# A change to a kernel

A Trainium2 kernel in raw Bass. Each change is traced through the code before it is run; then its result is given, and at the end why.

## The inputs

From the reference program:

~~~python
D_MODEL = 1024
BATCH = 1
SEQ = 256
DEPTH = 2
D_FF = 2816
FFN_RES_SCALE = 0.5
RMS_EPS = 1e-6
PLE_DIM = 256
QBLK = 128
A_HEADS = 8
A_KV_HEADS = 2
A_GROUP = A_HEADS // A_KV_HEADS
A_HEAD_DIM = 64
WINDOW = 128
B_HEADS = 8
B_Q_LORA = 256
B_KV_LORA = 128
B_NOPE_DIM = 64
B_ROPE_DIM = 32
B_V_DIM = 64
ROPE_THETA = 10000.0
C_HEADS = 16
C_HEAD_DIM = 64
FORGET_BIAS_CENTER = 3.0
N_EVEN = (DEPTH + 1) // 2
N_ODD = DEPTH // 2
EVEN_IN_SPLITS = (A_HEADS * A_HEAD_DIM, A_KV_HEADS * A_HEAD_DIM, A_KV_HEADS * A_HEAD_DIM, B_Q_LORA, B_KV_LORA, B_ROPE_DIM)
EVEN_IN_DIM = A_HEADS * A_HEAD_DIM + 2 * A_KV_HEADS * A_HEAD_DIM + B_Q_LORA + B_KV_LORA + B_ROPE_DIM
EVEN_MIX_DIM = A_HEADS * A_HEAD_DIM + B_HEADS * B_V_DIM
ODD_MIX_DIM = C_HEADS * C_HEAD_DIM
ODD_IN_DIM = 3 * ODD_MIX_DIM + C_HEADS
DEPTH_2 = 1
N_MEM = 256
EPS = 1e-6
NEG = -1e30
MOBA_HEADS = 8
MOBA_HD = 64
MOBA_WIDTH = MOBA_HEADS * MOBA_HD
MOBA_BLOCK = 256
MOBA_TOPK = 3
Q_CHUNK = 128
GMLP_GROUPS = 8
def setup_inputs(seed=0):
    out = dict(first_inputs(seed))
    for name, value in second_inputs(seed + 1).items():
        if name != "x":
            out[name + "_2"] = value
    return out
def setup_inputs(seed=0):
    import zlib
    import numpy as np
    out = dict(_drawn_inputs(seed))
    spreads = {}
    factors = {'ple_norm': 2.811,
     'ev_sinks': 3.7,
     'ev_cq_norm': 4.412,
     'ev_ckv_norm': 3.123,
     'norm_mix_g_2': 4.866,
     'gmlp_norm_g_2': 8.0,
     'norm_xa_g_2': 8.0,
     'norm_mem_g_2': 8.0,
     'norm_ffn_g_2': 30.88,
     'final_g_2': 31.968}
    for name, (base, spread) in spreads.items():
        noise = np.random.default_rng([zlib.crc32(name.encode()), seed]).standard_normal(out[name].shape)
        drawn = base * np.exp(spread * noise) if base else spread * noise
        out[name] = __import__('jax').numpy.asarray(drawn.astype(out[name].dtype))
    for name, factor in factors.items():
        out[name] = (out[name] * factor).astype(out[name].dtype)
    return out
~~~

## The kernel

This version passes the check below. Parts that the changes do not touch are left out, as marked.

~~~python
from contextlib import ExitStack
import concourse.bass as bass
from concourse import mybir
import numpy as np
F32 = mybir.dt.float32
F32R = mybir.dt.float32r
U32 = mybir.dt.uint32
BF16 = mybir.dt.bfloat16
F16 = mybir.dt.float16
ACT = mybir.ActivationFunctionType
ALU = mybir.AluOpType
AX = mybir.AxisListType.X
P = 128
T, D = 256, 1024
NT, KC = T // P, D // P
BLK, UB = 512, 4
FF, FC = 2816, 256
NFC = FF // FC
# ... lines 19 to 27 left out
HEADS_P, NKEYS, TOPK = 8, 128, 16
# ... lines 29 to 33 left out
RING = 3
# ... lines 35 to 41 left out
def stream_plan():
    ffn = NFC * 3
    plan = []
    for l in range(DEPTH):
        plan.append((f"ffa{l}", ffn))
        if l == 0:
            plan += [("ev_in", 6), ("uq", 1), ("ukv", 1), ("ev_out", units(D, D))]
        else:
            plan += [("od_in", units(D, 3 * D)), ("od_out", units(D, D))]
        plan += [(f"ffb{l}", ffn), (f"ple_proj{l}", 1), (f"ple_gate{l}", units(D, D))]
    plan += [("in2", units(D, 4608)), ("moba", units(512, D)), ("gmlp", units(512, D)),
             ("xkv", units(D, D)), ("out2", units(D, D)), ("xq", units(D, 512)), ("xo", units(512, D)),
             ("peer_q", units(D, 2048)), ("peer", NKEYS // EC * 4)]
# ... lines 55 to 92 left out
class Signal:
    def __init__(self, sem):
        self.sem, self.count, self.value, self.counted = sem, 0, {}, False
    def mark(self, *name):
        self.count += 1
        self.value[name] = self.count
        return self.sem, 1
    def also(self, *name):
        self.value[name] = self.count
# ... lines 102 to 110 left out
def build(nc, a, stop=None):
    with ExitStack() as ctx:
# ... lines 113 to 116 left out
        pe_done, act_done = Signal(sem("pe_done")), Signal(sem("act_done"))
        dve_done, pool_done = Signal(sem("dve_done")), Signal(sem("pool_done"))
        unit_loaded = [sem(f"unit_loaded{i}") for i in range(RING)]
        consts_loaded, more_consts_loaded, gains_loaded = sem("consts_loaded"), sem("more_consts_loaded"), sem("gains_loaded")
        x_loaded, x_begun = [sem(f"x_loaded{i}") for i in range(2)], sem("x_begun")
# ... lines 122 to 129 left out
        raw = sb("raw", [RING, UB, BLK])
        w_hi, w_lo = sb("w_hi", [RING, UB, BLK], F32R), sb("w_lo", [RING, UB, BLK], F32R)
        h = sb("h", [NT, D])
        x_both, a_both = sb("x_both", [KC, 2, T], F32R), sb("a_both", [EC, 2, T], F32R)
        x_hi, x_lo = x_both[:, :, 0, :], x_both[:, :, 1, :]
# ... lines 135 to 145 left out
        banks = ctx.enter_context(nc.psum_tensor("banks", [P, 8, BLK], F32))
        bank = [banks[:, b, :] for b in range(8)]
        ACC, BACK = (0, 1, 2, 3), 6
        def gu(c):
            return (0, 1) if c == 1 else (4, 5)
# ... lines 151 to 161 left out
        def gain(name, k):
            return gains[:, GAINS[name][0] + k:GAINS[name][0] + k + 1]
        def rstd(t, col=0):
            return small[:, col + 4 + t:col + 5 + t]
        def h_tile(t):
# ... lines 167 to 172 left out
        def f32(ap):
            return ap.bitcast(F32)
# ... lines 175 to 178 left out
        first, at = {}, 0
# ... lines 180 to 195 left out
        def load_unit(sp, u):
            if u - RING in plain:
                sp.wait_ge(*pe_done["used", u - RING])
            elif u >= RING:
                sp.wait_ge(*dve_done["w_lo", u - RING])
            size = P * UB * BLK
            sp.dma_start(raw[:, u % RING, :, :].rearrange("p b n -> p (b n)"),
                         a["w"][stored[u] * size:(stored[u] + 1) * size].rearrange("(p n) -> p n", p=P)).then_inc(unit_loaded[u % RING], 16)
        def split_hi(act, u):
            if u < N_UNITS and u not in plain:
                act.wait_ge(unit_loaded[u % RING], 16 * (u // RING + 1))
                if u >= RING:
                    act.wait_ge(*pe_done["used", u - RING])
                act.activation(w_hi[:, u % RING, :, :], raw[:, u % RING, :, :], ACT.Copy).then_inc(*act_done.mark("w_hi", u))
        def split_lo(e, u):
            if u < N_UNITS and u not in plain:
                e.wait_ge(*act_done["w_hi", u])
                e.tensor_tensor(w_lo[:, u % RING, :, :], raw[:, u % RING, :, :], f32(w_hi[:, u % RING, :, :]),
                                ALU.subtract).then_inc(*dve_done.mark("w_lo", u))
# ... lines 215 to 221 left out
        def split_hi_chunk(act, u, b):
            act.wait_ge(chunk_loaded[u][b], 16)
            act.activation(w_hi[:, u, b, :], raw[:, u, b, :], ACT.Copy).then_inc(*act_done.mark("w_hi", u, b))
            if b == UB - 1:
                act_done.also("w_hi", u)
        def split_lo_chunk(dve, u, b):
            dve.wait_ge(*act_done["w_hi", u, b])
            dve.tensor_tensor(w_lo[:, u, b, :], raw[:, u, b, :], f32(w_hi[:, u, b, :]),
                              ALU.subtract).then_inc(*dve_done.mark("w_lo", u, b))
            if b == UB - 1:
                dve_done.also("w_lo", u)
        def take(pe, u):
            pe.wait_ge(*act_done["w_hi", u])
            pe.wait_ge(*dve_done["w_lo", u])
            return u % RING
        def product(pe, out, s, b, width, hi, lo, start, stop):
            pe.matmul(out, hi, w_hi[:, s, b, 0:width], start=start, stop=False)
            pe.matmul(out, hi, w_lo[:, s, b, 0:width], start=False, stop=False)
            return pe.matmul(out, lo, w_hi[:, s, b, 0:width], start=False, stop=stop)
        def transpose_to(pe, out, src):
            return pe.transpose(out, src, ident[0:src.shape[0], 0:src.shape[0]])
        def wait_h(e, prev, half):
            if prev is None:
                e.wait_ge(x_loaded[half], 16)
            else:
                e.wait_ge(*dve_done["h", prev, half])
        def tensor_lift(pe, key, src, k0, chunks, b):
# ... lines 249 to 252 left out
            last.then_inc(*pe_done.mark("lift", key, k0))
        def scalar_lift(act, key, k0, chunks, b, gain_of, hi):
            act.wait_ge(*pe_done["lift", key, k0])
            for k in range(k0, min(k0 + 2, chunks)):
                act.activation(hi[:, k, :], bank[b][:, (k - k0) * T:(k - k0 + 1) * T], ACT.Copy,
                               scale=gain_of(k) if gain_of else 1.0).then_inc(*act_done.mark("lift_hi", key, k))
            act_done.also("lift_hi", key, k0)
        def vector_lift(dve, key, k0, chunks, b, gain_of, hi, lo):
            dve.wait_ge(*act_done["lift_hi", key, k0])
            for k in range(k0, min(k0 + 2, chunks)):
                part = bank[b][:, (k - k0) * T:(k - k0 + 1) * T]
                if gain_of:
                    dve.scalar_tensor_tensor(lo[:, k, :], part, gain_of(k), f32(hi[:, k, :]), ALU.mult,
                                             ALU.subtract).then_inc(*dve_done.mark("lift_lo", key, k))
                else:
                    dve.tensor_tensor(lo[:, k, :], part, f32(hi[:, k, :]),
                                      ALU.subtract).then_inc(*dve_done.mark("lift_lo", key, k))
            dve_done.also("lift_lo", key, k0)
        def wait_lift(pe, key, k):
            if k % 2 == 0:
                pe.wait_ge(*act_done["lift_hi", key, k])
                pe.wait_ge(*dve_done["lift_lo", key, k])
        def first_lift(k):
            return bank[(6, 7, 0, 1)[k]][:, 0:T]
        def tensor_first(pe, part):
            pe.wait_ge((x_begun, x_loaded[0])[part], 16)
            for k in (2 * part, 2 * part + 1):
# ... lines 280 to 336 stand in the diff
                    act.wait_ge(*act_done["square", key, t - 1])
                act.activation(junk[:, 0:width], src(t), ACT.Square,
                               accum_out=small[:, col + t:col + t + 1]).then_inc(*act_done.mark("square", key, t))
        def vector_mean(dve, key, width, col):
            dve.wait_ge(*act_done["square", key, 1])
            dve.tensor_scalar(small[:, col + 2:col + 4], small[:, col:col + 2], 1.0 / width, EPS,
# ... lines 343 to 347 left out
        def tensor_normed(pe, key, prev, part, banks=(6, 7, 2, 3)):
            wait_h(pe, prev, part)
            for i in (0, 1):
                tensor_lift(pe, key, h_chunk, 4 * part + 2 * i, KC, banks[2 * part + i])
        def scalar_normed(act, key, part, name, prev, banks=(6, 7, 2, 3), meanwhile=None):
            for i in (0, 1):
                scalar_lift(act, key, 4 * part + 2 * i, KC, banks[2 * part + i], lambda k: gain(name, k), x_hi)
            if part:
                wait_h(act, prev, 1)
                scalar_squares(act, key, h_tile, D, 0)
# ... lines 358 to 360 left out
        def vector_normed(dve, key, part, name, banks=(6, 7, 2, 3)):
            for i in (0, 1):
                vector_lift(dve, key, 4 * part + 2 * i, KC, banks[2 * part + i], lambda k: gain(name, k), x_hi, x_lo)
            if part:
                vector_mean(dve, key, D, 0)
# ... lines 366 to 368 left out
        def x_at(first=0):
            return (lambda k: x_hi[:, first + k, :]), (lambda k: x_lo[:, first + k, :])
        def a_at(first=0):
            return (lambda k: a_hi[:, first + k, :]), (lambda k: a_lo[:, first + k, :])
        def mixed_at():
            return ((lambda k: a_hi[:, k, :] if k < 4 else x_hi[:, k, :]),
                    (lambda k: a_lo[:, k, :] if k < 4 else x_lo[:, k, :]))
        def tensor_plain_unit(pe, u, operand, ks, pair, width, base, name):
            pe.wait_ge(unit_loaded[u % RING], 16 * (u // RING + 1))
            for t in range(NT):
                for k in ks:
                    last = pe.matmul(bank[pair[t]][:, 0:width], operand(k)[:, t * P:(t + 1) * P],
                                     raw[:, u % RING, base + k - ks[0], 0:width], start=k == ks[0], stop=k == ks[-1])
                last.then_inc(*pe_done.mark("block", *name, t))
            pe_done.also("used", u)
        def tensor_unit(pe, u, operand, chunks, ks, pair, width, base=0, ready=None, between=None, name=None):
            hi, lo = operand
            s = u % RING
            for t in range(NT):
                if t == 1 and between:
                    between()
                for k in ks:
                    if ready and t == 0:
                        ready(k)
                    last = product(pe, bank[pair[t]][:, 0:width], s, base + k - ks[0], width, hi(k)[:, t * P:(t + 1) * P],
                                   lo(k)[:, t * P:(t + 1) * P], k == 0, k == chunks - 1)
                last.then_inc(*pe_done.mark("unit", u, t))
                if name:
                    pe_done.also("block", *name, t)
            pe_done.also("used", u)
        def tensor_to_h(pe, stage, u0, operand, chunks, ready, hand, begun=False):
            for n in range(2):
                pair = ((6, 7) if begun else (4, 5), (0, 1))[n]
                for i, k0 in enumerate(range(0, chunks, UB)):
# ... lines 403 to 407 left out
                    take(pe, u)
                    tensor_unit(pe, u, operand, chunks, range(k0, k0 + UB), pair, BLK, ready=ready if n == 0 else None,
                                between=hand if n and chunks == UB else None,
                                name=(stage, n) if k0 + UB == chunks else None)
        def tensor_begun_rest(pe, stage, u, att, t, c):
            if t == 0 and c == 0:
                take(pe, u)
            pe.wait_ge(*dve_done["o_lo", att, UB * t + c])
            last = product(pe, bank[6 + t][:, :], u % RING, c, BLK, x_hi[:, 4 + c, t * P:(t + 1) * P],
                           x_lo[:, 4 + c, t * P:(t + 1) * P], False, c == UB - 1)
            if c == UB - 1:
                last.then_inc(*pe_done.mark("block", stage, 0, t))
                if t:
                    pe_done.also("used", u)
        def tensor_begin(pe, u, att, i):
            t, k = i // UB, i % UB
            if not i:
                take(pe, u)
            pe.wait_ge(*dve_done["o_lo", att, i])
            last = product(pe, bank[6 + t][:, :], u % RING, k, BLK, a_hi[:, k, t * P:(t + 1) * P], a_lo[:, k, t * P:(t + 1) * P],
# ... lines 428 to 430 left out
            if i == NT * UB - 1:
                pe_done.also("used", u)
# ... lines 433 to 438 left out
        def vector_to_h(dve, stage, n, begun=False):
            pair = ((6, 7) if begun else (4, 5), (0, 1))[n]
            for t in range(NT):
                dve.wait_ge(*pe_done["block", stage, n, t])
                cols = h[:, t, n * BLK:(n + 1) * BLK]
                dve.tensor_tensor(cols, bank[pair[t]][:, :], cols, ALU.add).then_inc(*dve_done.mark("h", stage, n, t))
            dve_done.also("h", stage, n)
        def ffn_up(n, c):
            return first[n] + (2 * c if c < 2 else 3 * c - 2)
# ... lines 448 to 454 stand in the diff
                if t == 1 and between:
                    between()
                for k in range(UB):
                    kk = i * UB + k
                    if ready and t == 0:
                        ready(kk)
                    last = product(pe, bank[gu(c)[t]][:, :], s, k, BLK, x_hi[:, kk, t * P:(t + 1) * P],
                                   x_lo[:, kk, t * P:(t + 1) * P], kk == 0, kk == KC - 1)
                last.then_inc(*pe_done.mark("unit", u, t))
                if i == 1:
                    pe_done.also("up", key, c, t)
            pe_done.also("used", u)
        def tensor_down_half(pe, key, c, half):
            s = ffn_down(key, c) % RING
# ... lines 469 to 474 left out
        def take_down(pe, key, c):
            take(pe, ffn_down(key, c))
# ... lines 477 to 494 left out
        def vector_back(dve, key, c, quarters):
# ... lines 496 to 498 left out
                    dve.wait_ge(*dve_done["mid", key, c, 1])
                rows = slice(q * BLOCK, (q + 1) * BLOCK)
                src = mid[rows, :, b * FC:(b + 1) * FC].rearrange("p t (f o j) -> p t f o j", f=2, j=BLOCK)
                for o in range(P // BLOCK):
                    dst = turned[o * BLOCK:(o + 1) * BLOCK, b, :, :].rearrange("p f (t o i) -> p t f o i", t=NT, i=BLOCK)
                    last = dve.transpose(dst[:, :, :, q, :], src[:, :, :, o, :])
# ... lines 505 to 513 stand in the diff
                tensor_up_half(pe, n, 1, 0, first[n] + 1)
# ... lines 515 to 522 stand in the diff
                    pe.wait_ge(*dve_done["mid", n, 0 if c == 2 else c - 1, t])
                tensor_up_half(pe, n, c, 0, ffn_up(n, c), free=free)
                tensor_up_half(pe, n, c, 1, ffn_up(n, c) + 1)
                take_down(pe, n, c - 2)
                for half in range(2):
                    tensor_down_half(pe, n, c - 2, half)
                pe_done.also("used", ffn_down(n, c - 2))
            tensor_back(pe, n, NFC - 1)
            for half in range(2):
                for c in (NFC - 2, NFC - 1):
# ... lines 533 to 535 left out
                    if half == 1:
                        pe_done.also("used", ffn_down(n, c))
                    if half == 1 and c == NFC - 2:
                        hand()
        def scalar_ffn(act, n, prev, hand):
            def silu(c):
                for t in range(NT):
                    act.wait_ge(*pe_done["up", n, c, t])
                    act.activation(gated[:, 2 * (c % 2) + t, :], bank[gu(c)[t]][:, 0:FC], ACT.Silu,
                                   scale=rstd(t)).then_inc(*act_done.mark("silu", n, c, t))
            def hi(c):
                b = c % 2
                act.wait_ge(*(pe_done if turned_by_tensor(c) else dve_done)["back", n, c])
                if c >= 2:
                    act.wait_ge(*pe_done["down", n, c - 2, 1])
                act.activation(a_hi[:, 2 * b:2 * b + 2, :], back_at(c),
                               ACT.Copy).then_inc(*act_done.mark("a_hi", n, c))
# ... lines 553 to 560 stand in the diff
            if n not in CROSSED:
                silu(0)
            for c in range(1, NFC):
                split_hi(act, ffn_up(n, c) + LEAD)
                if n in CROSSED and c == 1:
                    silu(0)
                split_hi(act, ffn_up(n, c) + 1 + LEAD)
# ... lines 568 to 575 left out
        def vector_ffn(dve, n, prev, hand):
            def both(c):
                for t in range(NT):
                    dve.wait_ge(*act_done["silu", n, c, t])
                    dve.scalar_tensor_tensor(mid[:, t, c % 2 * FC:(c % 2 + 1) * FC], bank[gu(c)[t]][:, FC:2 * FC], rstd(t),
                                             gated[:, 2 * (c % 2) + t, :], ALU.mult,
                                             ALU.mult).then_inc(*dve_done.mark("mid", n, c, t))
            def lo(c):
                b = c % 2
                dve.wait_ge(*act_done["a_hi", n, c])
                dve.tensor_tensor(a_lo[:, 2 * b:2 * b + 2, :], back_at(c), f32(a_hi[:, 2 * b:2 * b + 2, :]),
                                  ALU.subtract).then_inc(*dve_done.mark("a_lo", n, c))
# ... lines 588 to 595 stand in the diff
            if n not in CROSSED:
                both(0)
            for c in range(1, NFC):
                if n not in CROSSED or c > 1:
                    vector_back(dve, n, c - 1, (0, 1))
                split_lo(dve, ffn_up(n, c) + LEAD)
# ... lines 602 to 616 left out
        def vector_acc_to_h(dve, stage, key, c, scale, half):
# ... lines 618 to 622 left out
            dve_done.also("h", stage, half)
        ple_in, ple_gate = view(14848, 2, T), view(15360, NT, D)
        PLE_BANKS, PROJ_BANKS, GATE_BANKS = (6, 7, 1, 3), ((4, 5), (0, 2)), ((6, 7), (1, 3))
        def tensor_ple(pe, l, prev, hand):
            key, g0, p0 = f"ple{l}", first[f"ple_gate{l}"], first[f"ple_proj{l}"]
            take(pe, p0)
# ... lines 629 to 634 left out
            for n in range(2):
                for i in range(2):
# ... lines 637 to 639 left out
                    take(pe, u)
                    tensor_unit(pe, u, x_at(), KC, range(4 * i, 4 * i + 4), GATE_BANKS[n], BLK,
                                ready=(lambda k: wait_lift(pe, key, k)) if n == 0 else None, name=(key, n) if i else None)
        def scalar_ple_start(act, l, prev):
            act.wait_ge(p_loaded, 16 * (l + 1))
            act.wait_ge(*pe_done["used", ffn_down(f"ffb{l}", NFC - 2)])
            act.activation(a_hi[:, 2:4, :], ple_in, ACT.Copy).then_inc(*act_done.mark("ple_a_hi", l))
# ... lines 647 to 663 left out
        def vector_ple_start(dve, l):
            dve.wait_ge(*act_done["ple_a_hi", l])
            dve.tensor_tensor(a_lo[:, 2:4, :], ple_in, f32(a_hi[:, 2:4, :]),
                              ALU.subtract).then_inc(*dve_done.mark("ple_a_lo", l))
            vector_normed(dve, f"ple{l}", 0, f"ple{l}", PLE_BANKS)
        def vector_ple(dve, l, hand):
            key, g0, p0 = f"ple{l}", first[f"ple_gate{l}"], first[f"ple_proj{l}"]
            def adds(n):
# ... lines 672 to 680 left out
                dve_done.also("h", key, n)
# ... lines 682 to 702 left out
        def turned_out(e, by, key, i, places, b, scale):
            e.wait_ge(*pe_done["turn", key, i])
            for r0, r1, c0, c1, place in places:
                if by == 0:
                    last = e.activation(place, bank[b][r0:r1, c0:c1], ACT.Copy, scale=scale)
# ... lines 708 to 718 left out
        def scale_out(e, t, psum, place, col=0):
            if t == 0:
                return e.activation(place, psum, ACT.Copy, scale=rstd(t, col))
# ... lines 722 to 732 left out
        class Attention:
# ... lines 734 to 812 left out
            def scalar_out(self, act, r):
                act.wait_ge(*pe_done["values", self.key, r])
                for hi, lo, psum in self.outs(r):
                    last = act.activation(hi, psum, ACT.Copy)
                last.then_inc(*act_done.mark("o_hi", self.key, r))
            def scalar_weights(self, act, r):
                m = 2 * len(self.keys(self.steps[r][0]))
                act.wait_ge(*pe_done["weights", self.key, r])
                act.activation(ext[:, r % 2, 0:m * P], bank[2 + r % 2][:, 0:m * P],
                               ACT.Copy).then_inc(*act_done.mark("weights", self.key, r))
# ... lines 823 to 833 left out
            def vector_step(self, dve, s):
# ... lines 835 to 866 left out
                if self.at(s) and sink is not None:
                    dve.wait_ge(*dve_done["low", key, s])
                    dve.tensor_tensor(self.col(3, s), self.col(1, s), sink[:, h0:h0 + 2],
                                      ALU.subtract).then_inc(*dve_done.mark("gap", key, s))
# ... lines 871 to 879 left out
            def vector_out(self, dve, r):
                dve.wait_ge(*act_done["o_hi", self.key, r])
                for hi, lo, psum in self.outs(r):
                    last = dve.tensor_tensor(lo, psum, f32(hi), ALU.subtract)
# ... lines 884 to 897 left out
        def rotate(dve, key, x1, x2, cos, sin, t1, t2):
# ... lines 899 to 905 left out
            dve.tensor_tensor(x1, x1, t2, ALU.subtract).then_inc(*dve_done.mark("rot5", key))
# ... lines 907 to 937 left out
        def tensor_even(pe, prev, hand):
            e0, uq, ukv, o0 = first["ev_in"], first["uq"], first["ukv"], first["ev_out"]
            for at, n in enumerate((2, 1, 0)):
                pair, width = PIN_BANKS[n], EV_WIDTHS[n]
                for i in range(2):
# ... lines 943 to 952 left out
                    take(pe, u)
                    tensor_unit(pe, u, x_at(), KC, range(4 * i, 4 * i + 4), pair, width,
                                ready=(lambda k: wait_lift(pe, "mix0", k)) if n == 2 else None,
                                between=(lambda: tensor_normed(pe, "mix0", prev, 1)) if n == 2 and i == 0 else None,
                                name=("ev", n) if i else None)
            pe.wait_ge(*act_done["lift_hi", "cq", 0])
# ... lines 959 to 964 left out
            pe.wait_ge(*act_done["lift_hi", "ckv", 0])
# ... lines 966 to 1027 left out
        def scalar_even(act, prev, hand):
# ... lines 1029 to 1033 left out
            act.activation(ident_bf, ident, ACT.Copy)
            act.activation(causal_bf, const("causal")[:, P:T], ACT.Copy)
            act.wait_ge(alibi_loaded, 16)
            act.activation(one_j.bitcast(BF16), one_i, ACT.Copy).then_inc(*act_done.mark("masks"))
# ... lines 1038 to 1047 left out
            scalar_lift(act, "cq", 0, 2, 0, lambda k: gain("cq", k), latents)
            scalar_lift(act, "ckv", 0, 1, 1, lambda k: gain("ckv", k), latents[:, 2:3, :])
# ... lines 1050 to 1117 left out
        def pool_even(pool):
            pool.wait_ge(*dve_done["mid", "ffa0", 3, 1])
# ... lines 1120 to 1153 left out
        def tensor_odd(pe, prev, hand):
            o0 = first["od_in"]
            def unit(i):
                n, k0, u = i // 2, 4 * (i % 2), o0 + crossed(i)
                take(pe, u)
# ... lines 1159 to 1161 left out
                tensor_unit(pe, u, x_at(), KC, range(k0, k0 + 4), PAIRS_C[n], BLK,
                            ready=(lambda k: wait_lift(pe, "mix1", k)) if n == 0 else None,
# ... lines 1164 to 1170 left out
            for k in range(KC):
                last = pe.matmul(bank[0][0:2 * HEADS_C, 0:T], f_both[:, k, :, :].rearrange("p s h -> p (s h)"), x_hi[:, k, :],
                                 start=k == 0, stop=k == KC - 1)
                if k < KC - 1:
                    pe.matmul(bank[0][0:HEADS_C, 0:T], f_hi[:, k, :], x_lo[:, k, :], start=False, stop=False)
                if k == KC - 2:
                    pe.matmul(bank[0][0:HEADS_C, 0:T], f_hi[:, KC - 1, :], x_lo[:, KC - 1, :], start=False, stop=False)
# ... lines 1178 to 1233 left out
        def scalar_odd(act, prev, hand):
            o0 = first["od_in"]
            act.wait_ge(wf_loaded, 16)
            act.activation(f_hi[:, :, :], f_raw, ACT.Copy).then_inc(*act_done.mark("f_hi"))
# ... lines 1238 to 1269 left out
        def vector_odd(dve, hand):
            o0 = first["od_in"]
            dve.wait_ge(*act_done["f_hi"])
            dve.tensor_tensor(f_lo[:, :, :], f_raw, f32(f_hi[:, :, :]), ALU.subtract).then_inc(*dve_done.mark("f_lo"))
# ... lines 1274 to 1294 left out
            dve.tensor_tensor(lf, z, lf, ALU.subtract).then_inc(*dve_done.mark("forget", "logf"))
# ... lines 1296 to 1365 left out
        def tensor_moba_lift(pe, prev, part):
            wait_h(pe, prev, part)
# ... lines 1368 to 1383 left out
        def tensor_moba(pe, prev, hand):
            m0, mo, gm, kv, o2 = (first[n] for n in ("in2", "moba", "gmlp", "xkv", "out2"))
            def unit(i):
# ... lines 1387 to 1392 left out
                tensor_unit(pe, u, x_at(), KC, range(k0, k0 + 4), PAIRS_M[n], BLK,
                            ready=(lambda k: wait_lift(pe, "mix2", k)) if n == 0 else None,
# ... lines 1395 to 1440 left out
            def memory_half(n, u, meanwhile=None):
                for i in range(2):
                    take(pe, u + i)
                    tensor_unit(pe, u + i, x_at(), KC, range(4 * i, 4 * i + 4), ((4, 5), (0, 1))[n], BLK,
                                ready=(lambda k: wait_lift(pe, "mem", k)) if n == 0 else None, name=("mem", n) if i else None)
# ... lines 1446 to 1449 left out
            for n in range(2):
# ... lines 1451 to 1454 left out
                tensor_unit(pe, kv + n, a_at(), 4, range(4), MB_BANKS[n], BLK,
                            ready=(lambda k: wait_lift(pe, "uz", k)) if n == 0 else None, name=("mb", n))
            def lift_gates(part):
                pe.wait_ge(*dve_done["weighed", "mb", part])
# ... lines 1459 to 1462 left out
            for n in range(2):
                for i in range(2):
# ... lines 1465 to 1473 left out
                    tensor_unit(pe, u, x_at(), KC, range(4 * i, 4 * i + 4), ((4, 5), (0, 1))[n], BLK,
                                ready=(lambda k: wait_lift(pe, "gates", k)) if n == 0 else None,
# ... lines 1476 to 1678 left out
        def tensor_cross(pe, prev, hand):
# ... lines 1680 to 1687 left out
            def out_part(t, ks):
                for k in ks:
                    last = product(pe, bank[6 + t][:, :], xo % RING, k, BLK, a_hi[:, k, t * P:(t + 1) * P],
                                   a_lo[:, k, t * P:(t + 1) * P], k == 0, k == UB - 1)
                return last
            take(pe, q0)
# ... lines 1694 to 1698 left out
            take(pe, q0 + 1)
            queries(1, 0, range(4, 8)).then_inc(*pe_done.mark("block", "xq", 0, 0))
            queries(0, 1, range(2, 4)).then_inc(*pe_done.mark("used", q0))
# ... lines 1702 to 1707 left out
            pe_done.also("used", q0 + 1)
# ... lines 1709 to 1717 left out
            take(pe, xo)
# ... lines 1719 to 1729 left out
            pe_done.also("used", xo)
# ... lines 1731 to 1734 left out
        def scalar_cross(act, prev, hand):
# ... lines 1736 to 1746 left out
            act.activation(place, psum, ACT.Copy, scale=DX ** -0.5).then_inc(*act_done.mark("turned", "qx", 1))
# ... lines 1748 to 1820 left out
        second_hi = (x_hi[:, EC:KC, :], x_hi[:, 0:EC, :], a_hi[:, :, :])
        second_lo = (x_lo[:, EC:KC, :], x_lo[:, 0:EC, :], a_lo[:, :, :])
        scaled_h = shaped(one_i, NT, D)
        wide_hi, wide_lo = (x_hi[:, 0:EC, :], a_hi[:, :, :]), (x_lo[:, 0:EC, :], a_lo[:, :, :])
# ... lines 1825 to 1844 left out
        def tensor_scores(pe, n):
            pe.wait_ge(*act_done["turned", ("peer", n), 2])
            pe.wait_ge(keys_loaded, 16)
            for t in range(NT):
                if n:
                    pe.wait_ge(*act_done["scores", n - 1, t])
                if n in (1, 2):
                    pe.wait_ge(*dve_done["lift_lo", ("scaled", 2 - n), 2])
# ... lines 1853 to 1859 left out
        def scalar_scores(act, n):
            for t in range(NT):
                act.wait_ge(*pe_done["scores", n, t])
                l0 = t * 16 + PER * n
                act.activation(scores[:, l0:l0 + PER, :], bank[2 + t][:, :].rearrange("p (a b) -> p a b", a=PER),
                               ACT.Copy).then_inc(*act_done.mark("scores", n, t))
# ... lines 1866 to 1902 left out
        def vector_ranks(dve):
            dve.wait_ge(*dve_done["found", ("pairs", N_BLK - 1), True])
            dve.tensor_tensor(buf["expv"], value, value[:, :, 0:1].broadcast_to([P, n_pairs, TOPK]),
                              ALU.subtract).then_inc(*dve_done.mark("routed", "less"))
# ... lines 1907 to 1940 left out
        def vector_gather(dve, side, to):
# ... lines 1942 to 1948 left out
            dve_done.also("routed", to)
        def vector_rest(dve):
            dve.wait_ge(*act_done["routed", "weight"])
            dve.scalar_tensor_tensor(routed[:, 3, :], bank[0][:, 0:T], ROUTE_SCALE, routed[:, 2, :], ALU.mult,
                                     ALU.subtract).then_inc(*dve_done.mark("rest"))
        def scalar_by_rank(act, side):
            act.wait_ge(*dve_done["routed", "where"])
            act.activation(by_rank[side], keys_of[:, :, side, :].unsqueeze(3).broadcast_to([P, n_pairs, TOPK, TOPK]),
                           ACT.Copy).then_inc(*act_done.mark("routed", "ranked", side))
# ... lines 1958 to 1993 left out
        def scalar_table(act, o):
# ... lines 1995 to 1997 left out
            for i in range(2):
                act.activation(oct_table[:, o % N_STAGES, :, 4 * i:4 * i + 4, :].rearrange("p q t j -> p t q j"),
                               bank[((0, 1), (2, 3))[o % 2][i]][:, :].rearrange("p (t q j) -> p t q j", t=4, q=N_PIECES),
                               ACT.Copy, scale=1.0 / ROUTE_SCALE).then_inc(*act_done.mark("table", o))
# ... lines 2002 to 2018 left out
        def scalar_scaled(act):
            for t in range(NT):
                act.activation(scaled_h[:, t, :], h_tile(t), ACT.Copy, scale=rstd(t)).then_inc(*act_done.mark("scaled_h"))
# ... lines 2022 to 2028 left out
        def scalar_scaled_lift(act, half):
            for i in range(2):
                scalar_lift(act, ("scaled", half), 2 * i, EC, 2 + i, lambda k: gain("ffn", EC * half + k), wide_hi[half])
        def vector_scaled_lift(dve, half):
            for i in range(2):
                vector_lift(dve, ("scaled", half), 2 * i, EC, 2 + i, lambda k: gain("ffn", EC * half + k), wide_hi[half],
                            wide_lo[half])
        def tensor_experts(pe, c, half):
            n = N_BLK + c
            u = q0 + up_slot(c) + half
            s = take(pe, u)
            if c == 0:
                for part in range(2):
                    pe.wait_ge(*act_done["lift_hi", ("scaled", part), 2])
                    pe.wait_ge(*dve_done["lift_lo", ("scaled", part), 2])
# ... lines 2044 to 2048 left out
            for f in range(2):
                out = bank[PAIRS_P[half][f]]
                for k in range(KC):
                    both, hi = wide_both[k // EC][:, k % EC, :, :].rearrange("p s t -> p (s t)"), wide_hi[k // EC][:, k % EC, :]
                    at = k % 2 * 2 * P + f * P
                    if k:
                        pe.matmul(out[:, 0:T], w_lo[:, s, k // 2, at:at + P], hi, start=False, stop=False)
                    last = pe.matmul(out[:, :], w_hi[:, s, k // 2, at:at + P], both, start=k == 0, stop=k == KC - 1)
                    if not k:
                        pe.matmul(out[:, 0:T], w_lo[:, s, k // 2, at:at + P], hi, start=False, stop=False)
            last.then_inc(*pe_done.mark("block", "wide", n, half))
            pe_done.also("used", u)
        def evacuate(act, n):
            for t in range(NT):
                act.wait_ge(*pe_done["block", "wide", n, t])
                act.activation(qn[:, t, n * BLK:(n + 1) * BLK], bank[PAIRS_P[n % 2][t]][:, :], ACT.Copy,
# ... lines 2065 to 2067 left out
        def wide_part(half, part):
            b = PAIRS_P[half][0]
            return banks[:, b:b + 2, part * T:(part + 1) * T]
        def scalar_low(act, c, half):
# ... lines 2072 to 2074 left out
            act.activation(wide_stage(c, half), wide_part(half, 1), ACT.Copy).then_inc(*act_done.mark("low_out", c, half))
# ... lines 2076 to 2103 left out
        def scalar_second(act, c):
            if c >= 3:
                act.wait_ge(*pe_done["used", q0 + down_slot(c - 3) + 1])
            for b in range(2):
                act.wait_ge(*dve_done["weighed", c, b])
                act.activation(second_hi[c % 3][:, 2 * b:2 * b + 2, :], gated[:, 2 * b:2 * b + 2, :],
                               ACT.Copy).then_inc(*act_done.mark("second_hi_part", c, b))
            act_done.also("second_hi", c)
        def vector_second(dve, c):
            for b in range(2):
                dve.wait_ge(*act_done["second_hi_part", c, b])
                dve.tensor_tensor(second_lo[c % 3][:, 2 * b:2 * b + 2, :], gated[:, 2 * b:2 * b + 2, :],
                                  f32(second_hi[c % 3][:, 2 * b:2 * b + 2, :]),
                                  ALU.subtract).then_inc(*dve_done.mark("second_lo", c))
        def tensor_last(pe):
            c, u = N_CHUNKS - 1, q0 + down_slot(N_CHUNKS - 1)
            take(pe, u)
            pe.wait_ge(*act_done["second_hi", c])
            pe.wait_ge(*dve_done["second_lo", c])
            take(pe, u + 1)
            for t in range(NT):
                for half in range(2):
                    for f in range(EC):
                        last = product(pe, bank[2 * t + half][:, :], (u + f // 2) % RING, 2 * (f % 2) + half, BLK,
# ... lines 2128 to 2130 left out
        def tensor_second(pe, c, i):
            u = q0 + down_slot(c) + i
            s = take(pe, u)
# ... lines 2134 to 2146 left out
            pe_done.also("used", u)
        def tensor_peer(pe, prev):
            for s in range(N_SLOTS):
# ... lines 2150 to 2158 left out
                else:
                    take(pe, q0 + s)
                    if n >= 2 and not k0:
                        pe.wait_ge(*act_done["evacuated", n - 2, 1])
                    tensor_unit(pe, q0 + s, x_at(), KC, range(k0, k0 + UB), PAIRS_P[n % 2], BLK,
                                ready=(lambda k: wait_lift(pe, "ffn", k)) if n == 0 else None,
# ... lines 2165 to 2176 left out
        def scalar_peer(act, prev):
            for s in range(N_SLOTS):
# ... lines 2179 to 2200 left out
                if s == 32:
                    act.wait_ge(*pe_done["routed", "expv"])
                    act.activation(routed[:, 2, :], bank[0][:, 0:T], ACT.Copy, scale=ROUTE_SCALE).then_inc(*act_done.mark("routed", "weight"))
                if s == 37:
                    act.wait_ge(*pe_done["routed", "col_i"])
                    act.activation(routed[:, 0:2, :].rearrange("p a b -> p (a b)"), bank[1][:, :],
                                   ACT.Copy).then_inc(*act_done.mark("routed", "at"))
# ... lines 2208 to 2257 left out
        def sync_peer(sp):
            for s in range(N_SLOTS):
                if q0 + s + LEAD + RING < N_UNITS:
                    load_unit(sp, q0 + s + LEAD + RING)
# ... lines 2262 to 2269 left out
        final_row = one_i[:, 0:D]
        def out_cols(half):
            return slice(half * BLK, (half + 1) * BLK)
        def scalar_out(act):
            for t in range(NT):
                for half in range(2):
# ... lines 2276 to 2280 left out
                    act_done.also("last_square", t, half)
            act.wait_ge(*pool_done["last_rstd", 1])
            act.wait_ge(*dve_done["last_gained"])
            act.activation(h[:, 1, out_cols(0)], last_gained, ACT.Copy,
                           scale=small[:, 33:34]).then_inc(*act_done.mark("out", 1, 0))
        def vector_out(dve):
            for t in range(NT):
# ... lines 2288 to 2297 left out
                dve.tensor_scalar(small[:, 28 + t:29 + t], small[:, 24 + 2 * t:25 + 2 * t], 1.0 / D, EPS, ALU.mult,
# ... lines 2299 to 2301 left out
                dve.scalar_tensor_tensor(small[:, 30 + t:31 + t], small[:, 25 + 2 * t:26 + 2 * t], 1.0 / D, small[:, 28 + t:29 + t],
# ... lines 2303 to 2314 left out
        def sync_out(sp):
            for t, c0, c1, made in ((0, 0, D, dve_done["out", 0, 1]), (1, 0, BLK, act_done["out", 1, 0]),
                                    (1, BLK, D, dve_done["out", 1, 1])):
                sp.wait_ge(*made)
                sp.dma_start(a["out"][t * P:(t + 1) * P, c0:c1], h[:, t, c0:c1]).then_inc(out_stored, 16)
            sp.wait_ge(out_stored, 48)
        def tensor_program(pe):
            pe.wait_ge(consts_loaded, 16)
            for _ in range(WARM):
                transpose_to(pe, bank[5][:, 0:P], ident)
            tensor_first(pe, 0)
            for _ in range(WARM // 2):
                transpose_to(pe, bank[5][:, 0:P], ident)
            tensor_ffn(pe, "ffa0", None, lambda: tensor_normed(pe, "mix0", "ffa0", 0))
            pe.wait_ge(more_consts_loaded, 16)
            tensor_even(pe, "ffa0", lambda: tensor_normed(pe, "ffb0", "mix0", 0))
            tensor_ffn(pe, "ffb0", "mix0", lambda: tensor_normed(pe, "ple0", "ffb0", 0, PLE_BANKS))
            tensor_ple(pe, 0, "ffb0", lambda: tensor_normed(pe, "ffa1", "ple0", 0))
            tensor_ffn(pe, "ffa1", "ple0", lambda: tensor_normed(pe, "mix1", "ffa1", 0, MIX1_BANKS))
            tensor_odd(pe, "ffa1", lambda: tensor_normed(pe, "ffb1", "mix1", 0))
# ... lines 2335 to 2339 left out
        def scalar_program(act):
            act.wait_ge(gains_loaded, 16)
            act.activation(small[:, 80:81], gains[:, 0:1], ACT.Copy)
            scalar_first(act)
            scalar_ffn(act, "ffa0", None, lambda: scalar_normed(act, "mix0", 0, "mix0", "ffa0"))
            scalar_even(act, "ffa0", lambda: scalar_normed(act, "ffb0", 0, "ffb0", "mix0"))
# ... lines 2346 to 2355 left out
        def vector_program(dve):
            dve.wait_ge(gains_loaded, 16)
            vector_first(dve)
            vector_ffn(dve, "ffa0", None, lambda: vector_normed(dve, "mix0", 0, "mix0"))
# ... lines 2360 to 2371 left out
        def pool_program(pool):
            pool.wait_ge(consts_loaded, 16)
            pool_root(pool, "ffa0", 0)
# ... lines 2375 to 2389 left out
        def sync_program(sp):
            sp.dma_start(consts[:, 0:n_soon], a["consts"][:, 0:n_soon]).then_inc(consts_loaded, 16)
            sp.dma_start(gains[:, :], a["gains"]).then_inc(gains_loaded, 16)
            def load_x(c0, c1, loaded):
                sp.dma_start(h[:, :, c0:c1], a["x"][:, c0:c1].rearrange("(t p) d -> p t d", p=P)).then_inc(loaded, 16)
            load_x(0, T, x_begun)
            load_by_chunks(sp, 0, lambda: load_x(T, BLK, x_loaded[0]))
            load_x(BLK, D, x_loaded[1])
            load_by_chunks(sp, 1)
            load_by_chunks(sp, 2)
            for u in range(3, q0 + LEAD + RING):
# ... lines 2401 to 2427 left out
def pack_pipeline(up, down, c_up, c_down):
    if c_up == c_down:
        up = up.reshape(-1, 2, P, UB, 2, BLK // 2).transpose(0, 4, 2, 1, 3, 5).reshape(-1, P, UB, BLK)
        return np.concatenate([up, down])
    parts = [up[:2 * c_up]]
    n = len(up) // c_up
    for c in range(2, n):
        parts += [up[c * c_up:(c + 1) * c_up], down[(c - 2) * c_down:(c - 1) * c_down]]
    return np.concatenate(parts + [down[(n - 2) * c_down:]])
def pack_ffn(gate_up, down):
    gu = gate_up.reshape(D, 2, NFC, FC).transpose(0, 2, 1, 3).reshape(D, 2 * FF)
    dn = down.reshape(FF // P, P, 2, BLK).transpose(0, 2, 1, 3).reshape(-1, UB, P, BLK).transpose(0, 2, 1, 3)
    return pack_pipeline(pack(gu), dn, 2, 1)
def lay_out(x):
# ... lines 2442 to 2444 left out
    for l in range(DEPTH):
        stream.append(pack_ffn(x["ffa_w_gate_up"][l], x["ffa_w_down"][l]))
        if l == 0:
            w_in = x["ev_w_in"][0]
            n_q = HEADS_A * DA
            q = w_in[:, :n_q].reshape(D, KV_A, HEADS_A // KV_A, DA).transpose(0, 2, 1, 3).reshape(D, n_q)
            stream += [pack(np.concatenate([q, w_in[:, n_q:]], 1)), pack(x["ev_w_uq"][0], 384),
                       pack(x["ev_w_ukv"][0]), pack(x["ev_w_out"][0])]
        else:
            w_in = x["od_w_in"][0][:, :3 * D].reshape(D, 3, 2, BLK)
            stream += [pack(w_in.transpose(0, 2, 1, 3).reshape(D, 3 * D)), pack(x["od_w_out"][0])]
# ... lines 2456 to 2458 left out
    down = x["peer_w_down_2"][0].reshape(NKEYS, NKEYS, D).transpose(2, 1, 0).reshape(D, NKEYS * NKEYS)
    up = x["peer_w_up_2"][0].reshape(NKEYS, NKEYS, 2, BLK).transpose(1, 2, 0, 3)
    up = up.reshape(-1, UB, P, BLK).transpose(0, 2, 1, 3)
    stream.append(pack_pipeline(pack(down), up, 2, 2))
# ... lines 2463 to 2471 left out
    return {
        "w": np.concatenate(stream).reshape(-1), "x": x["x"][0], "gains": gains, "consts": consts, "alibi": alibi,
        "p0": rows(x["p"][0, 0].T), "p1": rows(x["p"][1, 0].T), "sinks": x["ev_sinks"][0],
        "w_f": rows(x["od_w_in"][0][:, 3 * D:]), "b_f": x["od_b_f"][0], "final_norm": x["final_norm"],
# ... lines 2476 to 2479 left out
def kernel(stop=None, **inputs):
# ... lines 2481 to 2485 left out
    a["out"] = nc.dram_tensor("out", (T, D), F32, kind="ExternalOutput").ap()
    build(nc, a, stop)
    got = run_bass_kernel_spmd(nc, [{f"in_{n}": v for n, v in arrays.items()}], core_ids=[0])
    return got.results[0]["out"].reshape(1, T, D)
~~~

## The check

Each version is built for the chip and then run in the instruction-level simulator with its race detector on. The run must end, and the outputs must be finite and agree with the reference within bounds. A version can fail by a data race, a semaphore race, a deadlock, NaN or inf, wrong values, a read of memory that it has not written, or a refusal by the build. The simulator fills memory that was never written with NaN and refuses most reads of bytes that still belong to an earlier tile. The race detector takes semaphore waits and drains, with what follows from them, as order. Queue order serves between TensorE's matmuls and transposes, except in the row-tile case below; on another engine it does not order a compute instruction's write after an earlier compute instruction's read, whatever the distance. It also counts as data races, when nothing orders them, two engines on one PSUM bank and 32-partition quadrant, reads included; two matmuls from different row tiles of one tiling mode into one bank and quadrant; and two Pool instructions in which different Q7 cores both read or both write the same 16 partitions, the cores being counted from each operand's start partition. A wait on an engine's compute instruction covers its earlier compute instructions. Most reads of SBUF or PSUM bytes last written under another tensor's name are refused, padding included.

## Change 1, to the kernel above

~~~diff
--- before.py
+++ after.py
@@ -280,57 +280,54 @@
                 for t in range(NT):
                     last = transpose_to(pe, first_lift(k)[:, t * P:(t + 1) * P], h_chunk(t, k))
                 last.then_inc(*pe_done.mark("lift", "ffa0", k))
-        def tensor_first_unit(pe):
-            for k in range(UB):
-                if k == 2:
+        def tensor_first_units(pe):
+            for k in range(KC):
+                if k == 1:
                     tensor_first(pe, 1)
+                if k == 3:
+                    tensor_normed(pe, "ffa0", None, 1)
+                u, b = k // UB, k % UB
                 pe.wait_ge(*act_done["lift_hi", "ffa0", k])
-                pe.wait_ge(*act_done["w_hi", 0, k])
+                pe.wait_ge(*act_done["w_hi", u, b])
                 for t in range(NT):
-                    pe.matmul(bank[gu(0)[t]][:, :], x_hi[:, k, t * P:(t + 1) * P], w_hi[:, 0, k, :], start=k == 0, stop=False)
+                    pe.matmul(bank[gu(0)[t]][:, :], x_hi[:, k, t * P:(t + 1) * P], w_hi[:, u, b, :], start=k == 0, stop=False)
                 pe.wait_ge(*dve_done["lift_lo", "ffa0", k])
                 for t in range(NT):
-                    pe.matmul(bank[gu(0)[t]][:, :], x_lo[:, k, t * P:(t + 1) * P], w_hi[:, 0, k, :], start=False, stop=False)
-                pe.wait_ge(*dve_done["w_lo", 0, k])
+                    pe.matmul(bank[gu(0)[t]][:, :], x_lo[:, k, t * P:(t + 1) * P], w_hi[:, u, b, :], start=False, stop=False)
+                pe.wait_ge(*dve_done["w_lo", u, b])
                 for t in range(NT):
-                    last = pe.matmul(bank[gu(0)[t]][:, :], x_hi[:, k, t * P:(t + 1) * P], w_lo[:, 0, k, :], start=False, stop=False)
-            last.then_inc(*pe_done.mark("used", 0))
-            tensor_normed(pe, "ffa0", None, 1)
+                    last = pe.matmul(bank[gu(0)[t]][:, :], x_hi[:, k, t * P:(t + 1) * P], w_lo[:, u, b, :], start=False,
+                                     stop=k == KC - 1)
+                    if k == KC - 1:
+                        last.then_inc(*pe_done.mark("up", "ffa0", 0, t))
+                if k == UB - 1:
+                    last.then_inc(*pe_done.mark("used", 0))
+            pe_done.also("used", 1)
+        def first_chunk(k):
+            if k < UB:
+                return first_lift(k)
+            return bank[2 + (k - UB) // 2][:, k % 2 * T:(k % 2 + 1) * T]
         def scalar_first(act):
-            for k in range(UB):
-                act.wait_ge(*pe_done["lift", "ffa0", k])
-                act.activation(x_hi[:, k, :], first_lift(k), ACT.Copy,
+            for k in range(KC):
+                act.wait_ge(*pe_done["lift", "ffa0", k if k < UB else k // 2 * 2])
+                act.activation(x_hi[:, k, :], first_chunk(k), ACT.Copy,
                                scale=gain("ffa0", k)).then_inc(*act_done.mark("lift_hi", "ffa0", k))
-                split_hi_chunk(act, 0, k)
-        def vector_first(dve):
-            for k in range(UB):
-                dve.wait_ge(*act_done["lift_hi", "ffa0", k])
-                dve.scalar_tensor_tensor(x_lo[:, k, :], first_lift(k), gain("ffa0", k), f32(x_hi[:, k, :]), ALU.mult,
-                                         ALU.subtract).then_inc(*dve_done.mark("lift_lo", "ffa0", k))
-                split_lo_chunk(dve, 0, k)
-        def scalar_first_rest(act):
-            wait_h(act, None, 1)
-            for k in (4, 6):
-                scalar_lift(act, "ffa0", k, KC, k // 2, lambda k: gain("ffa0", k), x_hi)
-                for b in (k - 4, k - 3):
-                    split_hi_chunk(act, 1, b)
+                split_hi_chunk(act, k // UB, k % UB)
             for b in range(UB):
                 split_hi_chunk(act, 2, b)
             scalar_squares(act, "ffa0", h_tile, D, 0)
-        def vector_first_rest(dve):
-            for k in (4, 6):
-                vector_lift(dve, "ffa0", k, KC, k // 2, lambda k: gain("ffa0", k), x_hi, x_lo)
-                for b in (k - 4, k - 3):
-                    split_lo_chunk(dve, 1, b)
+        def vector_first(dve):
+            for k in range(KC):
+                dve.wait_ge(*act_done["lift_hi", "ffa0", k])
+                dve.scalar_tensor_tensor(x_lo[:, k, :], first_chunk(k), gain("ffa0", k), f32(x_hi[:, k, :]), ALU.mult,
+                                         ALU.subtract).then_inc(*dve_done.mark("lift_lo", "ffa0", k))
+                split_lo_chunk(dve, k // UB, k % UB)
             for b in range(UB):
                 split_lo_chunk(dve, 2, b)
             vector_mean(dve, "ffa0", D, 0)
-        def wait_first(pe, k):
-            if k % 2 == 0:
-                pe.wait_ge(*act_done["lift_hi", "ffa0", k])
-                pe.wait_ge(*dve_done["lift_lo", "ffa0", k])
-            pe.wait_ge(*act_done["w_hi", k // UB, k % UB])
-            pe.wait_ge(*dve_done["w_lo", k // UB, k % UB])
+        def wait_chunk(pe, u, b):
+            pe.wait_ge(*act_done["w_hi", u, b])
+            pe.wait_ge(*dve_done["w_lo", u, b])
         def scalar_squares(act, key, src, width, col):
             for t in range(NT):
                 if t:
@@ -448,7 +445,7 @@
         def ffn_down(n, c):
             return first[n] + (3 * c + 6 if c < NFC - 2 else 2 * NFC + c)
         def tensor_up_half(pe, key, c, i, u, between=None, ready=None, free=None):
-            s = u if u < 2 else take(pe, u)
+            s = u if u < RING else take(pe, u)
             for t in range(NT):
                 if free:
                     free(t)
@@ -505,9 +502,9 @@
             last.then_inc(*dve_done.mark("back", key, c))
         def tensor_ffn(pe, n, prev, hand):
             def ready(k):
-                (wait_first(pe, k) if n == "ffa0" else wait_lift(pe, n, k))
+                wait_lift(pe, n, k)
             if n == "ffa0":
-                tensor_first_unit(pe)
+                tensor_first_units(pe)
             else:
                 tensor_up_half(pe, n, 0, 0, first[n], lambda: tensor_normed(pe, n, prev, 1), ready)
             if n in CROSSED:
@@ -515,8 +512,9 @@
                 tensor_up_half(pe, n, 0, 1, first[n] + 2, None, ready)
                 tensor_up_half(pe, n, 1, 1, first[n] + 3)
             else:
-                tensor_up_half(pe, n, 0, 1, first[n] + 1, None, ready)
-                tensor_up_half(pe, n, 1, 0, first[n] + 2)
+                if n != "ffa0":
+                    tensor_up_half(pe, n, 0, 1, first[n] + 1, None, ready)
+                tensor_up_half(pe, n, 1, 0, first[n] + 2, None, (lambda k: wait_chunk(pe, 2, k)) if n == "ffa0" else None)
                 tensor_up_half(pe, n, 1, 1, first[n] + 3)
             for c in range(2, NFC):
                 def free(t, c=c):
@@ -553,8 +551,6 @@
             if n != "ffa0":
                 split_hi(act, ffn_up(n, 0) + LEAD)
                 scalar_normed(act, n, 1, n, prev)
-            else:
-                scalar_first_rest(act)
             split_hi(act, first[n] + 1 + LEAD)
             if n == "ffa0":
                 act.wait_ge(*pool_done["rstd", n])
@@ -588,8 +584,6 @@
             if n != "ffa0":
                 split_lo(dve, ffn_up(n, 0) + LEAD)
                 vector_normed(dve, n, 1, n)
-            else:
-                vector_first_rest(dve)
             split_lo(dve, first[n] + 1 + LEAD)
             if n == "ffa0":
                 dve.wait_ge(*pool_done["rstd", n])
~~~

### Trace

1. The hunks, in order.
- Hunk 1, TensorE: `tensor_first_units` runs k = 0..7 over units 0 and 1 into `bank[gu(0)[t]]`, banks 4 and 5. `tensor_first(pe, 1)` (banks 0, 1) moves from k == 2 to k == 1. `tensor_normed(pe, "ffa0", None, 1)` (banks 2, 3) moves from after the loop to k == 3. The marks "up", ("used", 0) and ("used", 1) are set here.
- Hunk 1, ScalarE and VectorE: `first_chunk(k)` is new. The two `_rest` functions fold into `scalar_first` and `vector_first`, one k at a time. `wait_h(act, None, 1)` is removed, and `wait_chunk` replaces `wait_first`.
- Hunk 2: `take` is skipped for u < 3 instead of u < 2.
- Hunks 3 and 4: for "ffa0" the half on unit 1 is dropped, and unit 2 waits chunk by chunk.
- Hunks 5 and 6: the calls to the `_rest` functions are removed.

2. Names of signals. TensorE marks ("lift", "ffa0", k) for k = 0..3 in `tensor_first`. It marks k0 = 4 and k0 = 6 in `tensor_normed` with part 1, into `banks[2]` = 2 and `banks[3]` = 3. ScalarE waits on `k if k < UB else k // 2 * 2`, which gives 0, 1, 2, 3, 4, 4, 6, 6, and all of these are marked. ("lift_hi", k) and ("lift_lo", k) are marked for each k = 0..7. ("w_hi", u, b) and ("w_lo", u, b) are marked for u = 0, 1, 2. ("up", "ffa0", 0, t) comes from the last matmul of each t at k = 7. `pe_done.also("used", 1)` takes the count of ("up", "ffa0", 0, 1), the last reader of slot 1. At k = 3 only the ("used", 0) increment is attached and at k = 7 only the "up" ones, so no matmul carries two.

3. Layout of `first_chunk`. k = 4 gives `bank[2][:, 0:256]`, k = 5 gives `bank[2][:, 256:512]`, k = 6 gives `bank[3][:, 0:256]` and k = 7 gives `bank[3][:, 256:512]`. `scalar_lift` with k0 = 4, b = 2 read `bank[b][:, (k - k0) * T:(k - k0 + 1) * T]`, the same columns, so the values agree with the old path.

4. Can the waits form a cycle? TensorE at k = 1 waits for `x_loaded[0]`, and at k = 3 for `x_loaded[1]`. Both are DMAs that `sync_program` issues before any `load_unit`. ScalarE at k = 4 needs ("lift", 4), which TensorE issues at the top of k = 3, after ("lift_hi", 2), ("w_hi", 0, 2) and the VectorE marks for k = 2. Those come earlier in their queues. TensorE at k needs only ScalarE and VectorE work of index k, and that work needs lifts issued no later than the top of trip k. The chain runs forward, with no cycle.

5. The accumulation in banks 4 and 5. `start=k == 0` sits on the first matmul of each bank and `stop` on the last at k = 7. The transposes between them write banks 0, 1 and 2, 3. The Trainium skill, "PSUM — Partial Sum Buffer", states that a first matmul clears the written bits only of the bank that holds its output, so the sums in banks 4 and 5 survive. The second run of warm transposes into bank 5 precedes k = 0 on the same queue, and `start` then clears the bank.

6. The removed `wait_h(act, None, 1)`. `scalar_squares` reads `h_tile`, all 1024 columns. Is `x_loaded[1]` still ordered before it? ScalarE waits on ("lift", "ffa0", 4), and that transpose follows `wait_h(pe, None, 1)`, which is `x_loaded[1] >= 16`. ("lift", 2) follows `x_loaded[0]` and ("lift", 0) follows `x_begun`. The order follows through TensorE's waits.

7. Unit 2 without `take`. `tensor_up_half(pe, n, 1, 0, 2, ...)` has s = 2 and i = 0, so kk = 0..3 and `wait_chunk(pe, 2, kk)` runs at t = 0 before each chunk is read. At t = 1 every chunk has been waited for. Its outputs are `gu(1)` = banks 0, 1, read earlier as `first_lift(2)` and `first_lift(3)`. TensorE has waited on ("lift_hi", 7) and ("lift_lo", 7), which cover those reads. Units of later stages that go through `tensor_up_half` have u ≥ 3 and still call `take`.

8. Banks 6, 7, 0, 1 at k = 0..3. Each k has a bank of its own. VectorE reads `first_lift(k)` after ("lift_hi", k), and ScalarE then moves to another bank. TensorE's transposes for k = 2, 3 go to banks 0, 1 while the readers sit on banks 6, 7, so moving them one trip earlier puts no two engines on one bank.

9. Banks 2 and 3 at k = 4..7. Can ScalarE and VectorE read bank 2 together? ScalarE's queue at this point is:
- wait ("lift", 4), read `bank[2][:, 0:256]`, mark ("lift_hi", 4);
- `split_hi_chunk(act, 1, 0)`, which waits on `chunk_loaded[1][0]`;
- wait ("lift", 4) again, read `bank[2][:, 256:512]`, mark ("lift_hi", 5).

VectorE's queue at k = 4 is `dve.wait_ge(*act_done["lift_hi", "ffa0", 4])`, then a read of `bank[2][:, 0:256]` over all 128 partitions. This read follows ScalarE's k = 4 read. Nothing orders it against ScalarE's k = 5 read. ScalarE waits only on `pe_done` ("lift", 4) and on `chunk_loaded`. The ("lift", 4) mark was issued at the top of k = 3, so it carries VectorE's work only up to ("w_lo", 0, 2). VectorE's k = 4 read waits for no later ScalarE mark.

10. How the old code closed this. `scalar_lift` read both halves of the bank and then ran `act_done.also("lift_hi", key, k0)`, which moved the name ("lift_hi", 4) to the count of the second activation. `vector_lift` waited on that name before either of its reads, so VectorE entered bank 2 only after ScalarE had left it. The new `scalar_first` has no such `also`, so the name stays on the first read. The same PSUM page states that a ScalarE read and a VectorE read on one bank and quadrant collide even on disjoint columns, and the check counts reads. The pair repeats in bank 3: VectorE reads columns 0:256 at k = 6 while ScalarE reads columns 256:512 at k = 7.

11. Remaining places. `x_hi[:, k, :]` is written by ScalarE before TensorE and VectorE read it, under ("lift_hi", k). `split_hi(act, first[n] + 1 + LEAD)` keeps its position after the chunk splits and waits on ("used", u − 3), which is still marked. The value of `LEAD` and the body of `load_by_chunks` are left out. No buffer grows and no operand changes memory or engine.

12. Weighing. No deadlock, missing name or wrong layout was found, and the removed wait on `x_loaded[1]` is covered through ("lift", "ffa0", 4). The fault is the unordered pair of step 9: VectorE's `scalar_tensor_tensor` on `first_chunk(4)` and ScalarE's activation on `first_chunk(5)`, both in bank 2. No wait links them on any schedule, and they come within the first stage of the kernel. The forecast is a data race by PSUM bank conflict in bank 2, with bank 3 behind it.

Verdict before the run: it fails with a data race (chance of passing: 4 in 100).

### Result

The version failed with a data race.

~~~text
PsumBankConflict: PSUM bank conflict (core 0): DVE READ(banks) and the earlier Activation READ(banks) both use PSUM bank 2, partitions 0-31, and nothing orders them: the earlier instruction is Activation instruction #12 and engine DVE is only synchronized with Activation instructions through #10.
Prior Instruction I-11749 : ACT Activation wait:S[pe_done]>=5 out=[dt.float32r@x_both_set+2560:[[4096, 128], [1, 256]]] in=[dt.float32@banks_set+1280:[[4096, 128], [1, 256]], 0, dt.float32@gains_sb_set+5:[[115, 128], [1, 1]], 0] func=ActivationFunctionType.Copy  update:S[act_done]++1
Current Instruction I-14458 : DVE TensorScalarPtr wait:S[act_done]>=9 out=[dt.float32r@x_both_set+2304:[[4096, 128], [1, 256]]] in=[dt.float32@banks_set+1024:[[4096, 128], [1, 256]], dt.float32@gains_sb_set+4:[[115, 128], [1, 1]], dt.float32@x_both_set+2048:[[4096, 128], [1, 256]]] op0=AluOpType.mult reverse0=False op1=AluOpType.subtract reverse1=False apply_transpose=False is_tensor_scalar_addr=False is_scalar_tensor_tensor=True is_tensor_tensor_scan=False negate_second_output=False  update:S[dve_done]++1
~~~

## Trying a fix

Step 9 found this pair: I-11749 is Activation #12, `first_chunk(5)`; I-14458 is DVE on `first_chunk(4)`, whose `act_done` wait for 9 reaches only Activation #10. `vector_first` must wait for the bank's second ScalarE read, in bank 3 too; chunks 0 to 3 are safe.

~~~diff
--- before.py
+++ after.py
@@ -319,5 +319,5 @@
         def vector_first(dve):
             for k in range(KC):
-                dve.wait_ge(*act_done["lift_hi", "ffa0", k])
+                dve.wait_ge(*act_done["lift_hi", "ffa0", k if k < UB else k // 2 * 2 + 1])
                 dve.scalar_tensor_tensor(x_lo[:, k, :], first_chunk(k), gain("ffa0", k), f32(x_hi[:, k, :]), ALU.mult,
                                          ALU.subtract).then_inc(*dve_done.mark("lift_lo", "ffa0", k))
~~~

VectorE now enters bank 2 after ("lift_hi", 5) and bank 3 after ("lift_hi", 7), ScalarE's last reads there in this stage. ScalarE's trips 5 and 7 need only lifts that TensorE issued in trip 3 and weight chunks, so the later wait should close no cycle. Chunk order, marks and values stay. The remaining risk is a second fault, hidden until now, in a left-out body. Chance of passing: 90 in 100.

The patched version passed the check.

The run bears out the cause: with one `wait_ge` changed, the pair in bank 2 is ordered and the check passes; the patched version was not run on a chip. It is a cure and keeps the merged loop. VectorE gives up starting chunk 4 or 6 before ScalarE's next read, behind `split_hi_chunk`. Bank 3's half was not tested alone. ScalarE could instead wait for ("lift_lo", "ffa0", k - 1) at k = 5 and 7 (not run).

## Why change 1 failed

The rule: two engines may not use one PSUM bank and quadrant unordered, reads included. The check states it, and the Trainium skill, "PSUM — Partial Sum Buffer", agrees: on trn2 such reads, when they overlap in time, raise a collision error even on disjoint columns and mostly return wrong data, so a run on the chip would then go wrong (not run). Before the change, `act_done.also("lift_hi", key, k0)` in `scalar_lift` protected these reads.

The trace in hindsight. Steps 9 and 10 decided it, and both hold. The message's `pe_done>=5` matches step 2, since ("lift", "ffa0", 4) is TensorE's fifth mark. Steps 2, 4, 6 and 10 rested on left-out lines: the body of `tensor_lift`, `load_by_chunks`, `h_tile`, and the `__getitem__` of `Signal`. The bank 3 pair of step 10 follows from the code, but the failing run stopped earlier; the patched version orders that pair too.

To carry over. When a loop that handled two chunks of one PSUM bank under a shared signal is split into per-chunk signals, check whether a wait orders the second engine's access to chunk k against the first engine's access to chunk k + 1 in the same bank and quadrant. Disjoint columns do not separate them.
